# Page-number load and spread over the partitions: one transposed DMA and a one-hot matmul in place of eight broadcast DMAs

A Trainium2 kernel in raw Bass, reviewed for correctness before it was run.

## The reference

~~~python
import jax, jax.numpy as jnp
from jax import lax
import numpy as np
D_MODEL = 1024
BATCH = 1
SEQ = 256
DEPTH = 1
DEC_BATCH = 8
DEC_SEQ = 1
PAST_LEN = 2048
PAGE_SIZE = 128
HEAD_DIM = 64
ATT_HEADS = 8
ATT_W = ATT_HEADS * HEAD_DIM
MEM_HEADS = 4
MEM_W = MEM_HEADS * HEAD_DIM
CONV_W = D_MODEL // 4
MIX_W = ATT_W + CONV_W + MEM_W
PROJ_W = 3 * ATT_W + MEM_W + 3 * CONV_W
N_MEM = 256
CONV_K = 3
MOBA_BLOCK = 256
MOBA_TOPK = 3
Q_BLOCK = 128
N_EXPERTS = 32
TOP_K = 4
D_FF = D_MODEL
SWIGLU_LIMIT = 7.0
SWIGLU_ALPHA = 1.702
EXPERT_BLOCK = 128
LN_EPS = 1e-5
DN_ALPHA = (2 * DEPTH) ** 0.25
DN_BETA = (8 * DEPTH) ** -0.25
kernel_name = 'moba_shortconv_memxattn_moe_step'
def _layernorm(x, g, b):
    xf = x.astype(jnp.float32)
    xc = xf - jnp.mean(xf, -1, keepdims=True)
    var = jnp.mean(xc * xc, -1, keepdims=True)
    return (xc * lax.rsqrt(var + LN_EPS) * g.astype(jnp.float32) + b.astype(jnp.float32)).astype(x.dtype)
def _rms(x):
    xf = x.astype(jnp.float32)
    return (xf * lax.rsqrt(jnp.mean(xf * xf, -1, keepdims=True) + LN_EPS)).astype(x.dtype)
def _alibi_slopes():
    return 2.0 ** (-8.0 * jnp.arange(1, ATT_HEADS + 1, dtype=jnp.float32) / ATT_HEADS)
def _pad_to_blocks(parts):
    length = sum(p.shape[1] for p in parts)
    pad = (-length) % MOBA_BLOCK
    parts = list(parts)
    if pad:
        p0 = parts[0]
        parts.append(jnp.zeros((p0.shape[0], pad) + p0.shape[2:], p0.dtype))
    return jnp.concatenate(parts, axis=1) if len(parts) > 1 else parts[0]
def _moba_attention(q, k, v, q_start, slopes):
    B, Sq, H, hd = q.shape
    NB = k.shape[1] // MOBA_BLOCK
    kblk = k.reshape(B, NB, MOBA_BLOCK, H, hd)
    vblk = v.reshape(B, NB, MOBA_BLOCK, H, hd)
    kmean = jnp.mean(kblk.astype(jnp.float32), axis=2)
    qc_len = Q_BLOCK if Sq % Q_BLOCK == 0 else Sq
    n_chunks = Sq // qc_len
    n_sel = min(MOBA_TOPK, NB)
    scale = hd ** -0.5
    head_idx = jnp.arange(H)[:, None, None]
    slot_rank = jnp.arange(n_sel)
    offs = jnp.arange(MOBA_BLOCK)
    def chunk(args):
        qc, b, c = args
        pos = q_start + c * qc_len + jnp.arange(qc_len)
        own = pos // MOBA_BLOCK
        gate = jnp.einsum('qhd,nhd->hqn', qc.astype(jnp.float32), kmean[b])
        gate = jnp.where(jnp.arange(NB)[None, None, :] < own[None, :, None], gate, -jnp.inf)
        _, sel = lax.top_k(gate, n_sel)
        own_b = jnp.broadcast_to(own[None, :, None], (H, qc_len, 1)).astype(sel.dtype)
        blocks = jnp.concatenate([sel, own_b], axis=-1)
        ksel = kblk[b][blocks, :, head_idx, :]
        vsel = vblk[b][blocks, :, head_idx, :]
        key_pos = blocks[..., None] * MOBA_BLOCK + offs
        slot_ok = jnp.concatenate([slot_rank[None, :] < own[:, None], jnp.ones((qc_len, 1), bool)], axis=-1)
        valid = slot_ok[None, :, :, None] & (key_pos <= pos[None, :, None, None])
        dist = (pos[None, :, None, None] - key_pos).astype(jnp.float32)
        logits = jnp.einsum('qhd,hqnkd->hqnk', qc, ksel, preferred_element_type=jnp.float32) * scale - slopes[:, None, None, None] * dist
        probs = jax.nn.softmax(jnp.where(valid, logits, -jnp.inf), axis=(-2, -1))
        return jnp.einsum('hqnk,hqnkd->qhd', probs.astype(vsel.dtype), vsel)
    idx = jnp.arange(B * n_chunks)
    out = lax.map(chunk, (q.reshape(B * n_chunks, qc_len, H, hd), idx // n_chunks, idx % n_chunks))
    return out.reshape(B, Sq, H, hd)
def _mem_attention(q, mem_k, mem_v):
    logits = jnp.einsum('bthd,bmhd->bhtm', q, mem_k, preferred_element_type=jnp.float32) * (HEAD_DIM ** -0.5)
    probs = jax.nn.softmax(logits, axis=-1)
    return jnp.einsum('bhtm,bmhd->bthd', probs.astype(mem_v.dtype), mem_v)
def _short_conv(u, prev, w):
    T = u.shape[1]
    up = jnp.concatenate([prev.astype(u.dtype), u], axis=1)
    y = sum(w[i] * up[:, i:i + T] for i in range(CONV_K))
    return y, up[:, T:]
def _project(x, w_in):
    B, T, _ = x.shape
    p = x @ w_in
    cuts = [ATT_W, 2 * ATT_W, 3 * ATT_W, 3 * ATT_W + MEM_W, 3 * ATT_W + MEM_W + CONV_W, 3 * ATT_W + MEM_W + 2 * CONV_W]
    q, k, v, qm, gb, gc, h = jnp.split(p, cuts, axis=-1)
    heads = lambda t, n: t.reshape(B, T, n, HEAD_DIM)
    return heads(q, ATT_HEADS), heads(k, ATT_HEADS), heads(v, ATT_HEADS), heads(qm, MEM_HEADS), gb, gc, h
def _moe(x, w_router, b_router, w_gate_up, b_gate_up, w_down, b_down):
    D = x.shape[-1]
    xt = x.reshape(-1, D)
    N = xt.shape[0]
    M = N * TOP_K
    logits = (xt @ w_router).astype(jnp.float32) + b_router.astype(jnp.float32)
    top_v, top_e = lax.top_k(logits, TOP_K)
    gate_w = jax.nn.softmax(top_v, axis=-1)
    flat_e = top_e.reshape(M)
    order = jnp.argsort(flat_e)
    e_s = flat_e[order]
    tok_s = order // TOP_K
    w_s = gate_w.reshape(M)[order]
    counts = jnp.bincount(flat_e, length=N_EXPERTS)
    padded = (counts + EXPERT_BLOCK - 1) // EXPERT_BLOCK * EXPERT_BLOCK
    pad_end = jnp.cumsum(padded)
    pad_start = pad_end - padded
    start = jnp.cumsum(counts) - counts
    dest = pad_start[e_s] + jnp.arange(M) - start[e_s]
    n_blocks = (M + N_EXPERTS * (EXPERT_BLOCK - 1) + EXPERT_BLOCK - 1) // EXPERT_BLOCK
    buf = jnp.zeros((n_blocks * EXPERT_BLOCK, D), xt.dtype).at[dest].set(xt[tok_s])
    block_e = jnp.minimum(jnp.searchsorted(pad_end, jnp.arange(n_blocks) * EXPERT_BLOCK, side='right'), N_EXPERTS - 1)
    def expert_block(args):
        xb, e = args
        gu = xb @ w_gate_up[e] + b_gate_up[e]
        g, u = jnp.split(gu, 2, axis=-1)
        g = jnp.minimum(g, SWIGLU_LIMIT)
        u = jnp.clip(u, -SWIGLU_LIMIT, SWIGLU_LIMIT)
        hid = (u + 1.0) * g * jax.nn.sigmoid(SWIGLU_ALPHA * g)
        return hid @ w_down[e] + b_down[e]
    out = lax.map(expert_block, (buf.reshape(n_blocks, EXPERT_BLOCK, D), block_e)).reshape(n_blocks * EXPERT_BLOCK, D)
    y = jax.ops.segment_sum(out[dest] * w_s[:, None].astype(out.dtype), tok_s, num_segments=N)
    return y.reshape(x.shape)
def _finish(x, o_att, o_conv, o_mem, g_mix, w_out, ln1_g, ln1_b, w_router, b_router, w_gate_up, b_gate_up, w_down, b_down, ln2_g, ln2_b):
    B, T, _ = x.shape
    mix = jnp.concatenate([_rms(o_att.reshape(B, T, ATT_W)), _rms(o_conv), _rms(o_mem.reshape(B, T, MEM_W))], axis=-1) * g_mix
    x1 = _layernorm(DN_ALPHA * x + mix @ w_out, ln1_g, ln1_b)
    return _layernorm(DN_ALPHA * x1 + _moe(x1, w_router, b_router, w_gate_up, b_gate_up, w_down, b_down), ln2_g, ln2_b)
def setup_inputs(seed: int = 0) -> dict:
    key = jax.random.key(seed)
    ks = jax.random.split(key, 24)
    n_pages = PAST_LEN // PAGE_SIZE
    n_used = DEC_BATCH * n_pages
    n_phys = n_used + max(1, n_used // 4)
    f32 = jnp.float32
    nrm = lambda k, shape, s: jax.random.normal(k, shape, f32) * s
    x_prompt = nrm(ks[0], (BATCH, SEQ, D_MODEL), 1.0)
    x_sample = nrm(ks[1], (DEC_BATCH, DEC_SEQ, D_MODEL), 1.0)
    cache_k = nrm(ks[2], (DEPTH, n_phys, PAGE_SIZE, ATT_HEADS, HEAD_DIM), 1.0)
    cache_v = nrm(ks[3], (DEPTH, n_phys, PAGE_SIZE, ATT_HEADS, HEAD_DIM), DN_BETA)
    cache_mem_k = nrm(ks[4], (DEPTH, DEC_BATCH, N_MEM, MEM_HEADS, HEAD_DIM), 1.0)
    cache_mem_v = nrm(ks[5], (DEPTH, DEC_BATCH, N_MEM, MEM_HEADS, HEAD_DIM), 1.0)
    state_conv = nrm(ks[6], (DEPTH, DEC_BATCH, CONV_K - 1, CONV_W), 1.0)
    page_table = jax.random.permutation(ks[7], n_phys)[:n_used].reshape(DEC_BATCH, n_pages).astype(jnp.int32)
    mem_prompt = nrm(ks[8], (BATCH, N_MEM, D_MODEL), 1.0)
    w_in = nrm(ks[9], (DEPTH, D_MODEL, PROJ_W), D_MODEL ** -0.5)
    w_in = w_in.at[:, :, 2 * ATT_W:3 * ATT_W].multiply(DN_BETA)
    w_mem_kv = nrm(ks[10], (DEPTH, D_MODEL, 2 * MEM_W), D_MODEL ** -0.5)
    w_conv = nrm(ks[11], (DEPTH, CONV_K, CONV_W), CONV_K ** -0.5)
    g_mix = 1.0 + nrm(ks[12], (DEPTH, MIX_W), 0.02)
    w_out = nrm(ks[13], (DEPTH, MIX_W, D_MODEL), MIX_W ** -0.5 * DN_BETA)
    ln1_g = 1.0 + nrm(ks[14], (DEPTH, D_MODEL), 0.02)
    ln1_b = nrm(ks[15], (DEPTH, D_MODEL), 0.02)
    w_router = nrm(ks[16], (DEPTH, D_MODEL, N_EXPERTS), D_MODEL ** -0.5)
    b_router = nrm(ks[17], (DEPTH, N_EXPERTS), 0.01)
    w_gate_up = nrm(ks[18], (DEPTH, N_EXPERTS, D_MODEL, 2 * D_FF), D_MODEL ** -0.5 * DN_BETA)
    b_gate_up = nrm(ks[19], (DEPTH, N_EXPERTS, 2 * D_FF), 0.01)
    w_down = nrm(ks[20], (DEPTH, N_EXPERTS, D_FF, D_MODEL), D_FF ** -0.5 * DN_BETA)
    b_down = nrm(ks[21], (DEPTH, N_EXPERTS, D_MODEL), 0.01)
    ln2_g = 1.0 + nrm(ks[22], (DEPTH, D_MODEL), 0.02)
    ln2_b = nrm(ks[23], (DEPTH, D_MODEL), 0.02)
    return {'x_prompt': x_prompt, 'x_sample': x_sample, 'cache_k': cache_k, 'cache_v': cache_v,
            'cache_mem_k': cache_mem_k, 'cache_mem_v': cache_mem_v, 'state_conv': state_conv,
            'page_table': page_table, 'mem_prompt': mem_prompt, 'w_in': w_in, 'w_mem_kv': w_mem_kv,
            'w_conv': w_conv, 'g_mix': g_mix, 'w_out': w_out, 'ln1_g': ln1_g, 'ln1_b': ln1_b,
            'w_router': w_router, 'b_router': b_router, 'w_gate_up': w_gate_up, 'b_gate_up': b_gate_up,
            'w_down': w_down, 'b_down': b_down, 'ln2_g': ln2_g, 'ln2_b': ln2_b}
def reference(x_prompt, x_sample, cache_k, cache_v, cache_mem_k, cache_mem_v, state_conv, page_table, mem_prompt,
              w_in, w_mem_kv, w_conv, g_mix, w_out, ln1_g, ln1_b, w_router, b_router, w_gate_up, b_gate_up,
              w_down, b_down, ln2_g, ln2_b):
    slopes = _alibi_slopes()
    past_len = page_table.shape[1] * PAGE_SIZE
    hp, hs = x_prompt, x_sample
    Bp = hp.shape[0]
    Bs = hs.shape[0]
    kp_rows, vp_rows, conv_p, memk_p, memv_p, ks_rows, vs_rows, conv_s = [], [], [], [], [], [], [], []
    for l in range(DEPTH):
        ffn = (g_mix[l], w_out[l], ln1_g[l], ln1_b[l], w_router[l], b_router[l], w_gate_up[l], b_gate_up[l],
               w_down[l], b_down[l], ln2_g[l], ln2_b[l])
        q, k, v, qm, gb, gc, h = _project(hp, w_in[l])
        o_att = _moba_attention(q, _pad_to_blocks([k]), _pad_to_blocks([v]), 0, slopes)
        mk, mv = jnp.split(mem_prompt @ w_mem_kv[l], 2, axis=-1)
        mk = mk.reshape(Bp, N_MEM, MEM_HEADS, HEAD_DIM)
        mv = mv.reshape(Bp, N_MEM, MEM_HEADS, HEAD_DIM)
        o_mem = _mem_attention(qm, mk, mv)
        cz, c_state = _short_conv(gc * h, jnp.zeros((Bp, CONV_K - 1, CONV_W), hp.dtype), w_conv[l])
        hp = _finish(hp, o_att, gb * cz, o_mem, *ffn)
        kp_rows.append(k)
        vp_rows.append(v)
        conv_p.append(c_state)
        memk_p.append(mk)
        memv_p.append(mv)
        q, k, v, qm, gb, gc, h = _project(hs, w_in[l])
        rows = (Bs, past_len, ATT_HEADS, HEAD_DIM)
        k_all = _pad_to_blocks([cache_k[l, page_table].reshape(rows), k])
        v_all = _pad_to_blocks([cache_v[l, page_table].reshape(rows), v])
        o_att = _moba_attention(q, k_all, v_all, past_len, slopes)
        o_mem = _mem_attention(qm, cache_mem_k[l], cache_mem_v[l])
        cz, c_state = _short_conv(gc * h, state_conv[l], w_conv[l])
        hs = _finish(hs, o_att, gb * cz, o_mem, *ffn)
        ks_rows.append(k)
        vs_rows.append(v)
        conv_s.append(c_state)
    return (hp, hs, jnp.stack(kp_rows), jnp.stack(vp_rows), jnp.stack(conv_p), jnp.stack(memk_p), jnp.stack(memv_p),
            jnp.stack(ks_rows), jnp.stack(vs_rows), jnp.stack(conv_s))
_drawn_inputs = setup_inputs
def setup_inputs(seed=0):
    import zlib
    import numpy as np
    out = dict(_drawn_inputs(seed))
    spreads = {}
    factors = {'g_mix': 10.314,
     'b_router': 21.952,
     'b_gate_up': 26.204,
     'b_down': 8.0,
     'ln2_g': 7.633,
     'ln2_b': 8.018}
    for name, (base, spread) in spreads.items():
        noise = np.random.default_rng([zlib.crc32(name.encode()), seed]).standard_normal(out[name].shape)
        drawn = base * np.exp(spread * noise) if base else spread * noise
        out[name] = __import__('jax').numpy.asarray(drawn.astype(out[name].dtype))
    for name, factor in factors.items():
        out[name] = (out[name] * factor).astype(out[name].dtype)
    return out
~~~

## The kernel before

This version passed the check below.

Parts that the change does not touch are left out, as marked.

~~~python
from contextlib import ExitStack
import concourse.bass as bass
from concourse import mybir
ALU = mybir.AluOpType
ACT = mybir.ActivationFunctionType
AX = mybir.AxisListType
F32 = mybir.dt.float32
BF16 = mybir.dt.bfloat16
I32 = mybir.dt.int32
U32 = mybir.dt.uint32
BIG = 1.0e30
PARTS = 128
class Counter:
    def __init__(self, sem):
        self.sem, self.n = sem, 0
    def on(self, instruction):
        instruction.then_inc(self.sem, 1)
        self.n += 1
        return self.n
def layer_kernel(nc, x_prompt, x_sample, cache_k, cache_v, cache_mem_k, cache_mem_v, state_conv, page_table,
                 mem_prompt, w_in, w_mem_kv, w_conv, g_mix, w_out, ln1_g, ln1_b, w_router, b_router,
                 w_gate_up, b_gate_up, w_down, b_down, ln2_g, ln2_b,
                 y_prompt, y_sample, k_prompt, v_prompt, conv_prompt, mem_k_prompt, mem_v_prompt,
                 k_sample, v_sample, conv_sample):
    D = x_prompt.shape[2]
    NP = x_prompt.shape[1]
    NS = x_sample.shape[0]
    T = NP + NS
    KC = D // PARTS
    HD = 64
    HEADS = cache_k.shape[3]
    MHEADS = cache_mem_k.shape[3]
    AW = HEADS * HD
    MW = MHEADS * HD
    NMEM = mem_prompt.shape[1]
    PAGES = page_table.shape[1]
    NPHYS = cache_k.shape[1]
    PAST = PAGES * PARTS
    BLK = 256
    NBLK = PAST // BLK
    PC = w_in.shape[2] // PARTS
    E = w_router.shape[2]
    FF = w_down.shape[2]
    TOPK = 4
    SLOTS = 32
    PAIR = 2 * SLOTS
    GROUPS = PARTS // SLOTS
    MAX_BLOCKS = E + (T * TOPK) // (SLOTS + 1)
    ENTRIES = MAX_BLOCKS + 2
    STEPS = 1 + T // SLOTS
    HALF = D // 2
    QUARTER = D // 4
    DK = FF // (2 * PARTS)
    QSCALE = HD ** -0.5
    ALPHA = 2.0 ** 0.25
    EPS = 1e-5
    LIMIT = 7.0
    SW_ALPHA = 1.702
    ROWS = NS * HEADS
    MROWS = NS * MHEADS
    assert ROWS == 64 and NP == 256 and PARTS == page_table.shape[1] * NS and PC == 20
    CQ, CK, CV, CM, CB, CC, CH = 0, 4, 8, 12, 14, 16, 18
    OATT, OCONV, OMEM = 0, 4, 6
    ctx = ExitStack()
    with ctx:
        def sb(name, shape, dt=F32):
            return ctx.enter_context(nc.sbuf_tensor(name, shape, dt))
        def sem(name):
            return ctx.enter_context(nc.semaphore(name))
        CONSTS, SMALLS = 1330, 912
        gate_up_w = sb("gate_up_w", [PARTS, KC, 2 * FF])
        down_w = sb("down_w", [PARTS, KC, D])
        ring = [sb("ring_a", [PARTS, PAGES * AW]), sb("ring_b", [PARTS, PAGES * AW])]
        x_rows = sb("x_rows", [PARTS, 3, D])
        x_cols = sb("x_cols", [PARTS, KC, T])
        work = sb("work", [PARTS, 2 * KC * NMEM])
        consts = sb("consts", [PARTS, CONSTS])
        small = sb("small", [PARTS, SMALLS])
        page_of = sb("page_of", [PARTS, NS], I32)
        page_row = sb("page_row", [PARTS, 2 * NS], I32)
        topi = sb("topi", [PARTS, 3, 8], U32)
        seli = sb("seli", [ROWS, 8], U32)
        rowi = sb("rowi", [PARTS, 9], I32)
        k_turned_b = sb("k_turned_b", [PARTS, AW])
        block_expert = sb("block_expert", [1, ENTRIES], I32)
        last_block = sb("last_block", [1, E], I32)
        n_blocks = sb("n_blocks", [1, 2], I32)
        bank = [ctx.enter_context(nc.psum_tensor(f"bank{i}", [PARTS, 512], F32))[:, :] for i in range(8)]
        used = {"c": 0, "s": 0}
        def const(n, rows=PARTS):
            a = used["c"]
# ... lines 92 to 100 left out
        RA, RB = ring
# ... lines 102 to 106 left out
        at_scores = at
        scores = down_flat[:, at:at + PAGES * ROWS].rearrange("p (g r) -> p g r", g=PAGES)
        at += PAGES * ROWS
        mem_cols = down_flat[:, at:at + 4 * NMEM].rearrange("p (j t) -> p j t", j=4)
        stage = down_flat[:, at:at + 4 * NMEM]
# ... lines 112 to 126 left out
        w_o = gate_up_w[:, 4:8, :].rearrange("p s (u n) -> p (s u) n", u=2)
        mem_rows = work[:, 0:2 * D].rearrange("p (c d) -> p c d", c=2)
        mem_x = work[:, 2 * D:2 * D + KC * NMEM].rearrange("p (k t) -> p k t", k=KC)
        k_rows = work[:, 0:2 * AW].rearrange("p (c d) -> p c d", c=2)
        v_rows = work[:, 2 * AW:4 * AW].rearrange("p (c d) -> p c d", c=2)
        mkv_rows = work[:, 4 * AW:6 * AW].rearrange("p (c d) -> p c d", c=2)
        probs = work[:, 6 * AW:8 * AW].rearrange("p (b k) -> p b k", b=2)
        probs_t = work[:, 0:AW]
        k_turned = [work[:, AW:2 * AW], k_turned_b]
        o_masked = v_rows
        sample_parts = v_rows
        mem_probs = probs[0:MROWS, 1, NMEM:2 * NMEM]
        o_cols = x_cols
        bias_left = down_flat[0:3 * E, 0:2 * FF + D]
        bias_up = work[0:3 * E, 0:FF].bitcast(BF16)
        bias_down = work[0:3 * E, 6 * AW:6 * AW + D // 2].bitcast(BF16)
        expert_sum = RA[:, 2 * FF + D:2 * FF + D + KC * T].rearrange("p (j t) -> p j t", j=KC)
        ln2_gain, ln2_bias = RA[:, 6 * D:7 * D], RA[:, 7 * D:8 * D]
        rb = {"n": 0}
        def part_b(n, rows=PARTS):
            a = rb["n"]
            rb["n"] += n
            assert rb["n"] <= PAGES * AW
            return RB[0:rows, a:a + n]
        xg = part_b(HALF)
# ... lines 152 to 174 left out
        last_hot = const(1, 3 * E).bitcast(BF16)[:, 0:1]
        row_f = const(9)
        hot_chunk = const(4 * HEADS).rearrange("p (j h) -> p j h", j=4)
        q_head_cols = const(4 * NS * HEADS).rearrange("p (j b h) -> p j b h", j=4, b=NS)
# ... lines 179 to 190 left out
        g_cols = scratch(KC)
        page_f = scratch(NS)
        page_rows_f = scratch(2 * NS).rearrange("p (b i) -> p b i", b=NS)
        w_cols = scratch(6).rearrange("p (j i) -> p j i", j=2)
# ... lines 195 to 218 left out
        max8 = scratch(24).rearrange("p (c k) -> p c k", c=3)
        topf = scratch(24).rearrange("p (c k) -> p c k", c=3)
        w4 = scratch(3 * TOPK).rearrange("p (c k) -> p c k", c=3)
        w4s = scratch(3)
        chosen = part_b(3 * E // 2).bitcast(BF16).rearrange("p (c e) -> p c e", c=3)
        iota32 = scratch(E)
        nb = scratch(E)
        ends = scratch(E)
        starts = scratch(E)
        slots_g = part_b(3 * E).rearrange("p (c e) -> p c e", c=3)
        slot4 = scratch(3 * TOPK).rearrange("p (c k) -> p c k", c=3)
        slot_id = scratch(PAIR)
        logit_parts = work[:, 7 * AW:7 * AW + NP]
        rms_p = work[:, 6 * AW:6 * AW + 3 * NP].rearrange("p (s t) -> p s t", s=3)
        w_r = work[:, 4 * AW:4 * AW + KC * E].rearrange("p (k e) -> p k e", k=KC)
        expert_range = work[0:3 * E, 5 * AW:5 * AW + 2]
        block_id = work[0:3 * E, 5 * AW + 200:5 * AW + 201]
        block_ge = work[0:3 * E, 5 * AW + 264:5 * AW + 265]
        bias_hot = [work[0:3 * E, 5 * AW + 100 + i:5 * AW + 101 + i].bitcast(BF16)[:, 0:1] for i in range(2)]
        block_iota = work[0:1, 5 * AW + 300:5 * AW + 300 + ENTRIES]
        block_ef = work[0:1, 5 * AW + 400:5 * AW + 400 + ENTRIES]
        assert 400 + ENTRIES <= 512
        x_in, mem_in, pages_in, smalls_in = sem("x_in"), sem("mem_in"), sem("pages_in"), sem("smalls_in")
        w_q_in, w_k_in, w_v_in, w_m_in = sem("w_q_in"), sem("w_k_in"), sem("w_v_in"), sem("w_m_in")
        w_ch_in, w_mem_in, w_out_in, ln1_in = sem("w_ch_in"), sem("w_mem_in"), sem("w_out_in"), sem("ln1_in")
# ... lines 244 to 270 left out
        table_ready, parts_ready = sem("block_table"), sem("sample_parts")
        parts_copied, hot_ready, hot_used = sem("sample_parts_copied"), sem("slots_hot"), sem("slots_used")
        gat_ready, gat_copied, xgt_ready = sem("gathered"), sem("gathered_copied"), sem("gathered_turned")
        xgt_copied, gu_used = sem("gathered_turned_copied"), sem("gate_up_tiles_used")
        g_ready, sg_ready, hd_ready = sem("gate_clamped"), sem("sigmoid"), sem("hidden")
        hdt_ready, hdt_copied, gu_read = sem("hidden_turned"), sem("hidden_turned_copied"), sem("gate_up_read")
        dn_used, dn_copied, step_a = sem("down_tiles_used"), sem("down_copied"), sem("slot_equal")
        step_b, step_c, step_d = sem("slot_id_next"), sem("block_id_next"), sem("block_at_start")
        up_ready, bias_hot_ready, table_iota = sem("up_times_gate"), sem("bias_row_hot"), sem("block_numbers")
        rows_stored, conv_stored, y_ready = sem("key_value_rows_stored"), sem("conv_stored"), sem("y_ready")
        out_done, fin_sq, fin_rt = sem("outputs_stored"), sem("final_squares"), sem("final_root")
        gained, page_turned, page_copied = sem("final_rows_gained"), sem("page_turned"), sem("page_copied")
        page_scored, page_kept, q_cols_ready = sem("page_scored"), sem("page_scores_kept"), sem("query_columns")
        lgt_ready, lgt_copied, lgt_ones = sem("logit_parts"), sem("logit_parts_copied"), sem("logit_selector")
        inverse_ready, prompt_logits_read = sem("sample_rms_inverse"), sem("prompt_logits_read")
        ring_in = [[sem("ring_a_low_in"), sem("ring_a_high_in")], [sem("ring_b_low_in"), sem("ring_b_high_in")]]
        gu_in = [sem(f"gate_up_in{k}") for k in range(KC)]
        dn_in = [sem(f"down_in{k}") for k in range(DK)]
        dve_n, pool_n = Counter(sem("dve_step")), Counter(sem("pool_step"))
        tiles = ([("small", i) for i in range(3)] + [("xt", k) for k in range(KC)] + [("proj", CQ + j) for j in range(4)] +
                 [("qs", 0)] + [("proj", CC + j) for j in range(4)] + [("mt", k) for k in range(KC)] +
                 [("mkv", j) for j in range(4)] + [("proj", CK + j) for j in range(8)] +
                 [("proj", CM + j) for j in range(4)] + [("qms", 0)] +
                 [("kr", 0), ("kr", 1), ("vr", 0), ("vr", 1), ("ks", 0), ("vs", 0), ("mr", 0), ("mr", 1)])
        tile_no = {t: i for i, t in enumerate(tiles)}
        SPREAD_AFTER = {("qs", 0): (0, 1), ("mkv", 3): (2,), ("proj", CK + 4): (3,), ("proj", CM + 1): (4,)}
        units = [(True, h) for h in range(MHEADS)] + [(False, h) for h in range(HEADS)]
        NU = len(units)
        SCORE_SLOTS = 2 * NS
        FIRST_SLOT = 9
        TURN_FROM, TURN_PAGES = 5, 2
        TURNED = (NS - TURN_FROM) * 2 * TURN_PAGES
# ... lines 303 to 306 left out
        SPREAD_BEFORE_UNIT = {max(0, 4 * b - 3 - 2 * FIRST_SLOT): b for b in range(5, NS)}
        K_HALF = [1, 1] + [b % 2 for b in range(2, NS)]
# ... lines 309 to 312 left out
        MEM_BANK = [bank[4], bank[1], bank[0], bank[1]]
        MEMORY_AFTER = 1
        def keys_total(b):
            return 16 * K_HALF[:b + 1].count(K_HALF[b])
        def columns_of(pe, b):
            pe.wait_ge(om_ready, b + 1)
            for j in range(4):
                last = pe.matmul(bank[5][:, 320 + j * NS + b:321 + j * NS + b], o_masked[:, b % 2, j * PARTS:(j + 1) * PARTS],
                                 ones[:, 0:1], start=True, stop=True)
            last.then_inc(oc_ready, 1)
        def ln_square(c):
            return gate_up_w[:, 0, 0:D]
        block = ctx.enter_context(nc.Block())
        @block.sync
        def _(sp):
            sp.dma_start(x_rows[:, 0:2, :], x_prompt[0].rearrange("(c p) d -> p c d", p=PARTS)).then_inc(x_in, 16)
            sp.dma_start(x_rows[0:NS, 2, :], x_sample[:, 0, :]).then_inc(x_in, 16)
            with nc.allow_non_contiguous_dma(reason="page numbers, one a partition"):
                for b in range(NS):
                    sp.dma_start(page_of[:, b:b + 1],
                                 page_table[b].unsqueeze(1).broadcast_to([PAGES, PARTS // PAGES])).then_inc(pages_in, 16)
            w_in_k = w_in[0].rearrange("(k p) n -> p k n", p=PARTS)
            sp.dma_start(w_in_a[:, :, 0:512], w_in_k[:, :, 0:512]).then_inc(w_q_in, 16)
            sp.dma_start(w_in_b, w_in_k[:, :, 2048:2560]).then_inc(w_ch_in, 16)
            sp.dma_start(mem_rows, mem_prompt[0].rearrange("(c p) d -> p c d", p=PARTS)).then_inc(mem_in, 16)
            sp.dma_start(w_mem, w_mem_kv[0].rearrange("(k p) n -> p k n", p=PARTS)).then_inc(w_mem_in, 16)
            sp.wait_ge(ring_in[1][1], 16)
            sp.dma_start(w_in_a[:, :, 512:1024], w_in_k[:, :, 512:1024]).then_inc(w_k_in, 16)
            sp.wait_ge(ring_in[1][1], 32)
            sp.dma_start(w_in_a[:, :, 1024:1536], w_in_k[:, :, 1024:1536]).then_inc(w_v_in, 16)
            sp.dma_start(w_in_a[:, :, 1536:2048], w_in_k[:, :, 1536:2048]).then_inc(w_m_in, 16)
            sp.wait_ge(tile_ready, tile_no[("proj", CB + 1)] + 1)
            sp.wait_ge(k_scored, 2 * NS - 5)
# ... lines 346 to 380 left out
            sp.wait_ge(table_ready, 1)
            with sp.Fori(1, E) as e:
                last = sp.value_load(last_block[0:1, bass.ds(e - 1, 1)], min_val=0, max_val=MAX_BLOCKS - 1)
                for k in range(KC):
# ... lines 385 to 399 left out
        def _(pe):
            def tile_wait(i):
                if i >= 4:
                    pe.wait_ge(tile_copied, i - 3)
            def copied(t):
                pe.wait_ge(tile_copied, tile_no[t] + 1)
            def spread(b):
                if b >= 2:
                    pe.wait_ge(k_scored, 2 * (b - 1))
                pe.matmul(bank[6 + b % 2][:, :], row_pick(b), q_new, start=True, stop=True).then_inc(qb_ready, 1)
            def row_pick(b):
                return ident[0:NS, b:b + 1].broadcast_to([NS, PARTS])
            pe.wait_ge(eye_ready, 1)
            for i, (kind, n) in enumerate(tiles):
                out = bank[i % 4]
                tile_wait(i)
                if kind == "small":
                    if n == 0:
                        pe.wait_ge(smalls_in, 48)
                        last = pe.transpose(out[:, 0:KC], stage[0:KC, 0:PARTS], ident[0:KC, 0:KC])
                    elif n == 1:
                        for j in range(2):
                            last = pe.transpose(out[:, j * 3:j * 3 + 3], stage[0:3, 256 + j * 128:384 + j * 128], ident[0:3, 0:3])
                    else:
                        for j in range(2):
                            last = pe.transpose(out[:, j * 16:j * 16 + 16], stage[0:16, 512 + j * 128:640 + j * 128],
# ... lines 426 to 462 left out
                for b in SPREAD_AFTER.get((kind, n), ()):
                    copied(("qs", 0))
                    spread(b)
            def turn_page(m):
                slot = 2 * TURN_FROM + m // TURN_PAGES
                b, part = slot // 2, slot % 2
                g = (part + 1) * PAGES // 2 - TURN_PAGES + m % TURN_PAGES
                if m % TURN_PAGES == 0:
                    pe.wait_ge(ring_in[K_HALF[b]][part], keys_total(b))
# ... lines 472 to 487 left out
            for i in range(NU + 2):
                if i in SPREAD_BEFORE_UNIT:
                    spread(SPREAD_BEFORE_UNIT[i])
                if i < NU:
                    mem, h = units[i]
# ... lines 493 to 496 left out
                    for c in range(2):
                        out = bank[0][:, c * NP:(c + 1) * NP]
                        q = p_cols[p:p + HD, (CM if mem else CQ) + h // 2, c * PARTS:(c + 1) * PARTS]
                        last = pe.matmul(out, q, k, start=True, stop=mem)
                        if not mem:
                            if i == MHEADS:
                                pe.wait_ge(eyes_ready, 1)
                            last = pe.matmul(out, head_slope_eye[:, h, :], dist[:, PARTS * (1 - c):PARTS * (3 - c)],
                                             start=False, stop=True)
                    last.then_inc(sc_ready, 1)
                if 1 <= i <= NU:
# ... lines 508 to 534 left out
            pe.wait_ge(so_ready, 1)
            pe.matmul(bank[5][0:ROWS, 511:512], so_spread, ones[0:NS, 0:1], start=True, stop=True).then_inc(own_ready, 1)
            pe.wait_ge(k_scored, SCORE_SLOTS)
            pe.wait_ge(page_kept, NS - TURN_FROM)
# ... lines 539 to 621 left out
            for b in range(NS):
# ... lines 623 to 626 left out
                for g in range(PAGES):
                    if g % (PAGES // 2) == 0:
                        if g:
                            last.then_inc(unit_read, 1)
                        pe.wait_ge(ring_in[b % 2][g // (PAGES // 2)], ring_total(b))
                    grp = g % 4
                    last = pe.matmul(out[32 * grp:32 * grp + 32, :], scores[:, g, cols],
                                     ring[b % 2][:, g * AW:(g + 1) * AW], start=(g < 4), stop=(g >= PAGES - 4 and grp > 0))
                last.then_inc(unit_read, 1)
                if b == 0:
                    pe.wait_ge(po_copied, 1)
                pe.matmul(out[0:32, :], po_new[:, cols], v_new, start=False, stop=True).then_inc(pv_done, 1)
                if b == 1:
                    pe.wait_ge(rt_ready, 1)
# ... lines 641 to 694 left out
            pe.matmul(counts, ones_b, c1, start=False, stop=False)
            pe.matmul(counts, ones_b[0:NS, :], c2, start=False, stop=True).then_inc(cnt_ready, 1)
            pe.wait_ge(rp_ready, 1)
            for a, row in enumerate((starts, ends)):
# ... lines 699 to 744 left out
            def down(n, hot, e):
                pe.wait_ge(hdt_copied, n + 1)
                pe.wait_ge(dn_copied, n + 1)
                for h in range(2):
                    last = pe.matmul(p_down[h * PAIR:h * PAIR + SLOTS, :], hot.broadcast_to([3 * E, SLOTS]),
                                     bias_down[:, h * HALF:(h + 1) * HALF], start=True, stop=False)
                last.then_inc(hot_used, 1)
                for k in range(DK):
# ... lines 753 to 760 left out
            def add_pair(m, t):
                pe.wait_ge(sum_added, 8 * m + (2 * t + 2))
                for h in range(2):
                    parts = slice(h * PAIR, (h + 1) * PAIR)
                    last = pe.matmul(bank[6 + h][:, 0:T], out_rows[parts, t * PARTS:(t + 1) * PARTS],
                                     slot_weight_t[parts, 0:T], start=True, stop=True)
                last.then_inc(sum_ready, 1)
            gather(0)
# ... lines 769 to 777 left out
            turn_weights(0, 0, 0)
            with pe.Fori(0, MAX_BLOCKS // 2) as q:
                for side in (1, 0):
                    i, d = q * 2 + (2 - side), q * 2 + (1 - side)
                    with pe.If(i < count):
                        e_down = pe.value_load(block_expert[0:1, bass.ds(d, 1)], min_val=0, max_val=E - 1)
                        e_up = pe.value_load(block_expert[0:1, bass.ds(i, 1)], min_val=0, max_val=E - 1)
# ... lines 785 to 803 left out
                        turn_weights(i, pair, side)
                    with pe.Else():
                        pass
            turn_hidden(last_no)
# ... lines 808 to 815 left out
                add_pair(count, t)
            for c in range(3):
                rows = PARTS if c < 2 else NS
                for t in range(4):
                    if c == 0:
                        pe.wait_ge(sum_added, count * 8 + (2 * t + 4))
                    for h in range(2):
                        last = pe.transpose(bank[2 * c + h][0:rows, t * PARTS:(t + 1) * PARTS],
                                            expert_sum[:, 4 * h + t, c * PARTS:c * PARTS + rows], ident[:, :])
                last.then_inc(moe_ready, 1)
        @block.scalar
        def _(act):
            act.dma_start(stage[0:KC, 0:PARTS], g_mix[0].rearrange("(j p) -> j p", p=PARTS)).then_inc(smalls_in, 16)
            act.dma_start(stage[0:3, 256:512], w_conv[0]).then_inc(smalls_in, 16)
            act.dma_start(stage[0:2 * NS, 512:768], state_conv[0].rearrange("b r c -> (b r) c")).then_inc(smalls_in, 16)
            for i, (kind, n) in enumerate(tiles):
                src = bank[i % 4]
                act.wait_ge(tile_ready, i + 1)
                scale = 1.0
                if kind == "small":
                    dst, src = ((g_cols, src[:, 0:KC]), (w_cols, src[:, 0:6].rearrange("p (j i) -> p j i", j=2)),
                                (s_cols, src[:, 0:32].rearrange("p (j b r) -> p j b r", j=2, b=NS)))[n]
                elif kind == "xt":
                    dst, src = x_cols[:, n, :], src[:, 0:T]
                elif kind == "proj":
# ... lines 841 to 894 left out
            for b in range(TURN_FROM, NS):
                src = bank[3][:, (b - TURN_FROM) * wide:(b - TURN_FROM + 1) * wide]
                dst = scores[:, :, b * HEADS:(b + 1) * HEADS].rearrange("p (c j) r -> p c j r", c=2)
                act.activation(dst[:, :, PAGES // 2 - TURN_PAGES:, :],
                               src.rearrange("p (c j r) -> p c j r", c=2, j=TURN_PAGES), ACT.Copy).then_inc(page_kept, 1)
            def layernorm_root(n, rows, c):
# ... lines 901 to 994 left out
            sigmoid(0)
            with act.Fori(0, MAX_BLOCKS // 2) as q:
                for side in (1, 0):
                    i, d = q * 2 + (2 - side), q * 2 + (1 - side)
                    with act.If(i < count):
                        copy_hidden(d)
                        copy_weights(d)
# ... lines 1002 to 1005 left out
                        if side == 1:
                            copy_turned(q + 2)
                    with act.Else():
                        pass
            copy_hidden(last_no)
# ... lines 1011 to 1018 left out
                act.activation(ln_s[0:rows, c, 4:5], ln_s[0:rows, c, 3:4], ACT.Sqrt, bias=eps[0:rows], scale=1.0 / D)\
                   .then_inc(fin_rt, 1)
        @block.gpsimd
        def _(pool):
            def step(instruction):
                pool.wait_ge(pool_n.sem, pool_n.on(instruction))
            def iota(dst, pattern, base=0, cm=0):
                return pool.iota(dst, pattern, base=base, channel_multiplier=cm, allow_small_or_imprecise_dtypes=True)
            step(pool.memset(ident, 0.0))
            pool.affine_select(ident, ident, [[-1, PARTS]], ALU.not_equal, 1.0, base=0, channel_multiplier=1)\
                .then_inc(eye_ready, 1)
            pool.iota(rowi[:, 0:1], [[1, 1]], base=0, channel_multiplier=1).then_inc(rowi_ready, 1)
            pool.memset(ones, 1.0)
            step(pool.memset(tri, 1.0))
            step(pool.affine_select(tri, tri, [[1, PARTS]], ALU.is_ge, 0.0, base=-1, channel_multiplier=-1))
            pool.memset(ones_b, 1.0)
            step(pool.tensor_copy(tri_b, tri))
            pool.memset(eps, EPS)
            iota(iota8, [[1, 8]])
            for h in range(HEADS):
                pool.memset(slope8[:, h:h + 1], 2.0 ** (-8.0 * (h + 1) / HEADS))
            step(iota(dist, [[-1, 3 * PARTS]], base=PARTS, cm=1))
            step(pool.affine_select(dist, dist, [[-1, 3 * PARTS]], ALU.is_ge, BIG, base=PARTS, channel_multiplier=1))
            step(pool.memset(delta8, 1.0))
            step(pool.affine_select(delta8, delta8, [[1, NS], [0, HEADS]], ALU.is_equal, 0.0, base=0, channel_multiplier=-1))
            pool.memset(lg.rearrange("p c e -> p (c e)"), 0.0)
            iota(iota32, [[1, E]])
# ... lines 1046 to 1049 left out
            cache_row = "n (r t) h d -> (n r) (t h d)"
            rows_k = cache_k[0].rearrange(cache_row, r=2 * PARTS // PAGES)
            rows_v = cache_v[0].rearrange(cache_row, r=2 * PARTS // PAGES)
            def load_part(rows, b, half, part):
                width = PAGES * AW // 2
                pool.indirect_dma_start(ring[half][:, part * width:(part + 1) * width], None, rows,
                                        bass.IndirectOffsetOnAxis(ap=page_row[:, 2 * b + part:2 * b + part + 1], axis=0),
                                        bounds_check=2 * NPHYS * (PARTS // PAGES) - 1).then_inc(ring_in[half][part], 16)
            def load_keys(b):
                for part in range(2):
# ... lines 1060 to 1074 left out
            load_keys(NS - 2)
            iota(logits, [[1, PAGES], [PAGES, PARTS]], base=-PAST).then_inc(logits_iota, 1)
            u = p_cols[:, CC:CC + 2, :]
            step(pool.tensor_tensor(u, u, p_cols[:, CH:CH + 2, :], ALU.mult))
# ... lines 1079 to 1096 left out
            for j in range(2):
                cols = slice(j * PARTS, (j + 1) * PARTS)
                with nc.allow_non_contiguous_dma(reason="two rows of the convolution state"):
                    pool.dma_start(conv_prompt[0, 0][:, cols].rearrange("r p -> p r"), u[:, j, NP - 2:NP]).then_inc(conv_stored, 16)
                    pool.dma_start(conv_sample[0, :, 1, cols].rearrange("b p -> p b"), u[:, j, NP:T]).then_inc(conv_stored, 16)
            def load_router():
                pool.wait_ge(pv_ready, NU)
                iota(block_iota, [[1, ENTRIES]]).then_inc(table_iota, 1)
                with nc.allow_non_contiguous_dma(reason="rows of 128 bytes"):
                    pool.dma_start(w_r, w_router[0].rearrange("(k p) e -> p k e", p=PARTS)).then_inc(router_in, 16)
                pool.dma_start(br_row, b_router[0][None, :].broadcast_to([PARTS, E])).then_inc(router_in, 16)
# ... lines 1108 to 1118 left out
        def _(dve):
            def step(instruction):
                dve.wait_ge(dve_n.sem, dve_n.on(instruction))
            dve.wait_ge(rowi_ready, 1)
            step(dve.tensor_scalar(rowi[:, 1:2], rowi[:, 0:1], HEADS - 1, None, ALU.bitwise_and))
            step(dve.tensor_scalar(rowi[:, 2:3], rowi[:, 0:1], 3, 3, ALU.logical_shift_right, ALU.bitwise_and))
            step(dve.tensor_scalar(rowi[:, 3:4], rowi[:, 0:1], 5, None, ALU.logical_shift_right))
            step(dve.tensor_scalar(rowi[:, 4:5], rowi[:, 0:1], 3, None, ALU.bitwise_and))
            step(dve.tensor_scalar(rowi[:, 5:6], rowi[:, 0:1], 2, 7, ALU.logical_shift_right, ALU.bitwise_and))
            step(dve.tensor_scalar(rowi[:, 6:7], rowi[:, 0:1], 3, None, ALU.logical_shift_right))
            step(dve.tensor_scalar(rowi[:, 7:8], rowi[:, 0:1], 31, None, ALU.bitwise_and))
            step(dve.tensor_scalar(rowi[:, 8:9], rowi[:, 0:1], 6, None, ALU.logical_shift_right))
            step(dve.tensor_copy(row_f, rowi[:, :]))
            dve.wait_ge(pages_in, 16 * NS)
            step(dve.tensor_copy(page_f, page_of[:, :]))
            step(dve.tensor_scalar(page_f, page_f, float(PARTS // PAGES), row_f[:, 1:2], ALU.mult, ALU.add))
            for i in range(2):
                step(dve.tensor_scalar(page_rows_f[:, :, i], page_f, 2.0, float(i), ALU.mult, ALU.add))
            dve.tensor_copy(page_row[:, :], page_rows_f.rearrange("p b i -> p (b i)")).then_inc(page_rows_ready, 1)
            dve.wait_ge(const_ready, 1)
            step(dve.tensor_scalar(hot8, iota8, row_f[:, 1:2], None, ALU.is_equal))
            step(dve.tensor_tensor(slope8, slope8, hot8, ALU.mult))
            step(dve.tensor_reduce(slope, slope8, AX.X, ALU.add))
            step(dve.tensor_scalar(row_sel, iota8[:, 0:4], row_f[:, 2:3], None, ALU.is_equal))
            step(dve.tensor_scalar(sum_groups, iota8, 32.0 - NS, row_f[:, 7:8], ALU.add, ALU.is_equal))
            step(dve.tensor_scalar(grp_sel, iota8[:, 0:4], row_f[:, 3:4], None, ALU.is_equal))
            step(dve.tensor_scalar(q_sel, iota8[:, 0:2], 4.0, row_f[:, 3:4], ALU.mult, ALU.add))
            step(dve.tensor_scalar(q_sel, q_sel, row_f[:, 5:6], None, ALU.is_equal))
            for q in range(2):
                step(dve.tensor_scalar(hot4[:, q, :], iota8[:, 0:MHEADS], row_f[:, 4:5], q_sel[:, q:q + 1],
                                       ALU.is_equal, ALU.mult))
            step(dve.tensor_scalar(dsel, iota8[0:ROWS], row_f[0:ROWS, 6:7], None, ALU.is_equal))
            step(dve.tensor_scalar(last_hot, row_f[0:3 * E, 7:8], float(E - 1), None, ALU.is_equal))
            dve.wait_ge(tile_copied, tile_no[("proj", CQ + 3)] + 1)
            for j in range(4):
                step(dve.tensor_scalar(hot_chunk[:, j, :], iota8, -2.0 * j, row_f[:, 8:9], ALU.add, ALU.is_equal))
                last = dve.tensor_tensor(q_head_cols[:, j], p_cols[:, CQ + j, NP:T].unsqueeze(2).broadcast_to([PARTS, NS, HEADS]),
                                         hot_chunk[:, j, :].unsqueeze(1).broadcast_to([PARTS, NS, HEADS]), ALU.mult)
            last.then_inc(q_cols_ready, 1)
            def score_keys(slot):
                b, part = slot // 2, slot % 2
                half, first = K_HALF[b], part * PAGES // 2
                n = PAGES // 2 - (TURN_PAGES if b >= TURN_FROM else 0)
                r = ring[half][:, first * AW:(first + n) * AW]
                dve.wait_ge(ring_in[half][part], keys_total(b))
                if part == 0:
                    dve.wait_ge(qb_ready, b + 1)
                pages_r = r.rearrange("p (g n) -> p g n", g=n)
                q = bank[6 + b % 2][:, :].unsqueeze(1).broadcast_to([PARTS, n, AW])
                step(dve.tensor_tensor(pages_r, pages_r, q, ALU.mult))
                unit_steps(2 * (slot - FIRST_SLOT) + 1)
                dve.tensor_reduce(scores[:, first:first + n, b * HEADS:(b + 1) * HEADS],
                                  r.rearrange("p (g h d) -> p g h d", g=n, h=HEADS), AX.X, ALU.add).then_inc(k_scored, 1)
            def unit_steps(i):
                n = i - 1
                if 0 <= n < NU:
# ... lines 1175 to 1178 left out
                    pn = probs[:, n % 2, :].rearrange("p (c k) -> p c k", c=2)
                    dve.tensor_tensor(pn, pn, row_inv[:, n % 2, :].unsqueeze(2).broadcast_to([PARTS, 2, NP]), ALU.mult)\
                       .then_inc(norm_done, 1)
                if 0 <= i < NU:
                    dve.wait_ge(sc_ready, i + 1)
                    dve.tensor_reduce(neg_max[:, i % 2, :], bank[0][:, :].rearrange("p (c k) -> p c k", c=2), AX.X,
                                      ALU.max, negate=True).then_inc(mx_ready, 1)
            for slot in range(SCORE_SLOTS):
                unit_steps(2 * (slot - FIRST_SLOT))
# ... lines 1188 to 1194 left out
            dve.tensor_tensor(so_spread.rearrange("p (b h) -> p b h", b=NS), delta8.rearrange("p (b h) -> p b h", b=NS),
                              so.unsqueeze(1).broadcast_to([NS, NS, HEADS]), ALU.mult).then_inc(so_ready, 1)
            def layernorm_center(c, banks, order):
                rows = PARTS if c < 2 else NS
# ... lines 1199 to 1231 left out
            for i in range(4):
                l = logits[:, i * 512:(i + 1) * 512]
                step(dve.scalar_tensor_tensor(l, l, slope[0:ROWS], bank[i][0:ROWS, :], ALU.mult, ALU.add))
            lb = logits.rearrange("p (j n q) -> p j n q", j=PAGES, n=NBLK)
            step(dve.tensor_tensor(lb, lb, pen.unsqueeze(1).unsqueeze(3).broadcast_to([ROWS, PAGES, NBLK, BLK // PAGES]),
                                   ALU.add))
# ... lines 1238 to 1273 left out
            dve.wait_ge(mm_ready, 1)
            dve.tensor_reduce(mstat[:, 0:1], bank[4][0:MROWS, 0:NMEM], AX.X, ALU.max, negate=True).then_inc(mm_max, 1)
            dve.wait_ge(mm_exp, 1)
            step(dve.reciprocal(mstat[:, 2:3], mstat[:, 1:2]))
# ... lines 1278 to 1312 left out
            dve.reciprocal(rms_s, rms_s).then_inc(inverse_ready, 1)
            dve.tensor_scalar(sum_logits, iota32, row_f[:, 7:8], None, ALU.is_equal).then_inc(lgt_ones, 1)
            dve.wait_ge(pv_done, NS)
            dve.wait_ge(unit_read, 2 * NS)
# ... lines 1317 to 1355 left out
            def slots(n):
# ... lines 1357 to 1360 left out
                dve.tensor_tensor(slot_eq, slot_id.unsqueeze(1).unsqueeze(1).broadcast_to([PARTS, 3, TOPK, PAIR]),
                                  slot4.unsqueeze(3).broadcast_to([PARTS, 3, TOPK, PAIR]), ALU.is_equal).then_inc(step_a, 1)
                dve.wait_ge(step_a, n + 1)
                dve.tensor_scalar(slot_id, slot_id, float(PAIR), None, ALU.add).then_inc(step_b, 1)
                dve.tensor_reduce(slot_hot, slot_eq.rearrange("p c k s -> p c s k"), AX.X, ALU.add).then_inc(hot_ready, 1)
            def slot_weights(n):
# ... lines 1367 to 1384 left out
            def bias_rows(n, side):
                dve.wait_ge(step_c, n + 1)
                dve.tensor_scalar(block_ge, block_id, expert_range[:, 0:1], None, ALU.is_ge).then_inc(step_d, 1)
                dve.wait_ge(step_d, n + 1)
                dve.scalar_tensor_tensor(bias_hot[side], block_id, expert_range[:, 1:2], block_ge, ALU.is_lt, ALU.mult)\
# ... lines 1390 to 1470 left out
_INS = ['x_prompt', 'x_sample', 'cache_k', 'cache_v', 'cache_mem_k', 'cache_mem_v', 'state_conv', 'page_table',
        'mem_prompt', 'w_in', 'w_mem_kv', 'w_conv', 'g_mix', 'w_out', 'ln1_g', 'ln1_b', 'w_router', 'b_router',
        'w_gate_up', 'b_gate_up', 'w_down', 'b_down', 'ln2_g', 'ln2_b']
def kernel(**inputs):
# ... lines 1475 to 1479 left out
    for name in _INS:
        a = np.ascontiguousarray(inputs[name])
        arrays[f"in_{name}"] = a
        args.append(nc.dram_tensor(f"in_{name}", a.shape, mybir.dt.from_np(a.dtype), kind="ExternalInput").ap())
# ... lines 1484 to 1487 left out
    for i, shape in enumerate(outs):
        args.append(nc.dram_tensor(f"out_{i}", shape, F32, kind="ExternalOutput").ap())
# ... lines 1490 to 1493 left out
~~~

## The change

The change shortens the path from the page table to the row numbers that the key and value gathers need. One small transposed DMA on the scalar queue replaces eight broadcast DMAs on the sync queue and brings the table in as [PAGES, NS]. The numbers are converted to fp32, and a matmul with a 0/1 matrix built on GpSimd repeats each page number over its eight partitions in PSUM. VectorE then forms the row numbers straight from PSUM, and the sync queue can start on the large weights sooner.

~~~diff
--- before.py
+++ after.py
@@ -75,9 +75,9 @@
         x_cols = sb("x_cols", [PARTS, KC, T])
         work = sb("work", [PARTS, 2 * KC * NMEM])
         consts = sb("consts", [PARTS, CONSTS])
         small = sb("small", [PARTS, SMALLS])
-        page_of = sb("page_of", [PARTS, NS], I32)
+        page_of = sb("page_of", [PAGES, NS], I32)
         page_row = sb("page_row", [PARTS, 2 * NS], I32)
         topi = sb("topi", [PARTS, 3, 8], U32)
         seli = sb("seli", [ROWS, 8], U32)
         rowi = sb("rowi", [PARTS, 9], I32)
@@ -227,8 +227,10 @@
         starts = scratch(E)
         slots_g = part_b(3 * E).rearrange("p (c e) -> p c e", c=3)
         slot4 = scratch(3 * TOPK).rearrange("p (c k) -> p c k", c=3)
         slot_id = scratch(PAIR)
+        page_hot = work[0:PAGES, 6 * AW:6 * AW + PARTS]
+        page_nos = work[0:PAGES, 6 * AW + PARTS:6 * AW + PARTS + NS]
         logit_parts = work[:, 7 * AW:7 * AW + NP]
         rms_p = work[:, 6 * AW:6 * AW + 3 * NP].rearrange("p (s t) -> p s t", s=3)
         w_r = work[:, 4 * AW:4 * AW + KC * E].rearrange("p (k e) -> p k e", k=KC)
         expert_range = work[0:3 * E, 5 * AW:5 * AW + 2]
@@ -279,8 +281,9 @@
         up_ready, bias_hot_ready, table_iota = sem("up_times_gate"), sem("bias_row_hot"), sem("block_numbers")
         rows_stored, conv_stored, y_ready = sem("key_value_rows_stored"), sem("conv_stored"), sem("y_ready")
         out_done, fin_sq, fin_rt = sem("outputs_stored"), sem("final_squares"), sem("final_root")
         gained, page_turned, page_copied = sem("final_rows_gained"), sem("page_turned"), sem("page_copied")
+        page_hot_ready, page_f_ready, page_spread = sem("page_spreader"), sem("page_numbers"), sem("page_numbers_spread")
         page_scored, page_kept, q_cols_ready = sem("page_scored"), sem("page_scores_kept"), sem("query_columns")
         lgt_ready, lgt_copied, lgt_ones = sem("logit_parts"), sem("logit_parts_copied"), sem("logit_selector")
         inverse_ready, prompt_logits_read = sem("sample_rms_inverse"), sem("prompt_logits_read")
         ring_in = [[sem("ring_a_low_in"), sem("ring_a_high_in")], [sem("ring_b_low_in"), sem("ring_b_high_in")]]
@@ -326,12 +329,8 @@
         @block.sync
         def _(sp):
             sp.dma_start(x_rows[:, 0:2, :], x_prompt[0].rearrange("(c p) d -> p c d", p=PARTS)).then_inc(x_in, 16)
             sp.dma_start(x_rows[0:NS, 2, :], x_sample[:, 0, :]).then_inc(x_in, 16)
-            with nc.allow_non_contiguous_dma(reason="page numbers, one a partition"):
-                for b in range(NS):
-                    sp.dma_start(page_of[:, b:b + 1],
-                                 page_table[b].unsqueeze(1).broadcast_to([PAGES, PARTS // PAGES])).then_inc(pages_in, 16)
             w_in_k = w_in[0].rearrange("(k p) n -> p k n", p=PARTS)
             sp.dma_start(w_in_a[:, :, 0:512], w_in_k[:, :, 0:512]).then_inc(w_q_in, 16)
             sp.dma_start(w_in_b, w_in_k[:, :, 2048:2560]).then_inc(w_ch_in, 16)
             sp.dma_start(mem_rows, mem_prompt[0].rearrange("(c p) d -> p c d", p=PARTS)).then_inc(mem_in, 16)
@@ -409,8 +408,11 @@
                 pe.matmul(bank[6 + b % 2][:, :], row_pick(b), q_new, start=True, stop=True).then_inc(qb_ready, 1)
             def row_pick(b):
                 return ident[0:NS, b:b + 1].broadcast_to([NS, PARTS])
             pe.wait_ge(eye_ready, 1)
+            pe.wait_ge(page_hot_ready, 1)
+            pe.wait_ge(page_f_ready, 1)
+            pe.matmul(bank[7][:, 0:NS], page_hot, page_nos, start=True, stop=True).then_inc(page_spread, 1)
             for i, (kind, n) in enumerate(tiles):
                 out = bank[i % 4]
                 tile_wait(i)
                 if kind == "small":
@@ -824,8 +826,10 @@
                                             expert_sum[:, 4 * h + t, c * PARTS:c * PARTS + rows], ident[:, :])
                 last.then_inc(moe_ready, 1)
         @block.scalar
         def _(act):
+            with nc.allow_non_contiguous_dma(reason="page numbers, turned"):
+                act.dma_start(page_of[:, :], page_table.rearrange("b g -> g b")).then_inc(pages_in, 16)
             act.dma_start(stage[0:KC, 0:PARTS], g_mix[0].rearrange("(j p) -> j p", p=PARTS)).then_inc(smalls_in, 16)
             act.dma_start(stage[0:3, 256:512], w_conv[0]).then_inc(smalls_in, 16)
             act.dma_start(stage[0:2 * NS, 512:768], state_conv[0].rearrange("b r c -> (b r) c")).then_inc(smalls_in, 16)
             for i, (kind, n) in enumerate(tiles):
@@ -1027,8 +1031,13 @@
             step(pool.memset(ident, 0.0))
             pool.affine_select(ident, ident, [[-1, PARTS]], ALU.not_equal, 1.0, base=0, channel_multiplier=1)\
                 .then_inc(eye_ready, 1)
             pool.iota(rowi[:, 0:1], [[1, 1]], base=0, channel_multiplier=1).then_inc(rowi_ready, 1)
+            step(pool.memset(page_hot, 1.0))
+            spread = PARTS // PAGES
+            step(pool.affine_select(page_hot, page_hot, [[1, PARTS]], ALU.is_ge, 0.0, base=0, channel_multiplier=-spread))
+            pool.affine_select(page_hot, page_hot, [[-1, PARTS]], ALU.is_ge, 0.0, base=spread - 1, channel_multiplier=spread)\
+                .then_inc(page_hot_ready, 1)
             pool.memset(ones, 1.0)
             step(pool.memset(tri, 1.0))
             step(pool.affine_select(tri, tri, [[1, PARTS]], ALU.is_ge, 0.0, base=-1, channel_multiplier=-1))
             pool.memset(ones_b, 1.0)
@@ -1128,11 +1137,12 @@
             step(dve.tensor_scalar(rowi[:, 6:7], rowi[:, 0:1], 3, None, ALU.logical_shift_right))
             step(dve.tensor_scalar(rowi[:, 7:8], rowi[:, 0:1], 31, None, ALU.bitwise_and))
             step(dve.tensor_scalar(rowi[:, 8:9], rowi[:, 0:1], 6, None, ALU.logical_shift_right))
             step(dve.tensor_copy(row_f, rowi[:, :]))
-            dve.wait_ge(pages_in, 16 * NS)
-            step(dve.tensor_copy(page_f, page_of[:, :]))
-            step(dve.tensor_scalar(page_f, page_f, float(PARTS // PAGES), row_f[:, 1:2], ALU.mult, ALU.add))
+            dve.wait_ge(pages_in, 16)
+            dve.tensor_copy(page_nos, page_of[:, :]).then_inc(page_f_ready, 1)
+            dve.wait_ge(page_spread, 1)
+            step(dve.tensor_scalar(page_f, bank[7][:, 0:NS], float(PARTS // PAGES), row_f[:, 1:2], ALU.mult, ALU.add))
             for i in range(2):
                 step(dve.tensor_scalar(page_rows_f[:, :, i], page_f, 2.0, float(i), ALU.mult, ALU.add))
             dve.tensor_copy(page_row[:, :], page_rows_f.rearrange("p b i -> p (b i)")).then_inc(page_rows_ready, 1)
             dve.wait_ge(const_ready, 1)
~~~

## The check

The check is the build for the chip, then a run in the instruction-level simulator with its race detector on. The run must end, and the outputs must be finite and agree with the reference within bounds. The ways it can end:

A. it passes
B. a data race: two accesses to the same memory (SBUF, PSUM or DRAM) that nothing orders, a PSUM bank conflict among them
C. a semaphore race: a wait that different increments can meet, or an increment or clear that is not ordered with a wait and can change what the wait sees
D. deadlock or hang: instructions wait on each other for ever, whether the build finds the cycle, the simulator stops, or the run times out
E. NaN or inf turns up in an output or on the way
F. wrong values: finite, but they differ from the reference by more than the check allows
G. a read of memory that was never written or still holds another tile's data, or an access out of bounds
H. the build refuses the kernel: no space, an operand or instruction that the hardware rules do not allow, or a check of the builder such as low-precision accumulation
I. the chip stops the program with an error

## The review, before the run

**Values and layout.** PAGES is 16, NS is 8 and `spread` is 8. The first `affine_select` keeps `i - 8p >= 0` and the second keeps `7 + 8p - i >= 0`, so `page_hot[p, i]` is 1 exactly when `i // 8 == p`.

The matmul has K=16, M=128, N=8 and gives `out[m, b] = page_table[b, m // 8]`, which is what the old broadcast DMAs placed. `row_f[:, 1:2]` is `p & 7` as before. Page numbers are below 160, so fp32 is exact.

**Operand rules.** Both matmul operands start at partition 0. The output is one part of one bank. The VectorE op has one PSUM tensor input and an SBUF pointer scalar. The strided DMA is inside `allow_non_contiguous_dma`, without a cast. All 128 x 8 words that are read have been written. Safe.

**Semaphores and progress.**
- `pages_in` gets 16 from one DMA, and the wait is now 16.
- `page_hot_ready`, `page_f_ready` and `page_spread` each have one increment and one wait at 1.
- GpSimd waits only on its own steps before `page_hot_ready`.
- VectorE needs `rowi_ready` and the DMA, then TensorE answers with `page_spread`. There is no cycle.

**The borrowed `work` columns.** `page_hot` and `page_nos` occupy columns 3072 to 3207 of partitions 0 to 15. `mem_x` covers 2048 to 4095. ScalarE writes it only after the `mt` tiles, whose `tile_ready` increments follow the spreading matmul on TensorE. `mem_rows` ends at 2048. GpSimd and VectorE both hand over to TensorE by semaphore. Safe.

**`page_hot` on GpSimd.** The memset and the first select are wrapped in `step`, and the last one signals TensorE. Safe.

**Bank 7.** This place deserves the least trust. TensorE writes `bank[7][:, 0:NS]` and signals `page_spread`. VectorE then reads it in `step(dve.tensor_scalar(page_f, bank[7][:, 0:NS], ...))`.

The next writer is `spread(1)`, which writes `bank[6 + b % 2][:, :]`, all 512 columns of bank 7. It runs straight after tile `("qs", 0)`, because `SPREAD_AFTER` maps that tile to `(0, 1)`.

`spread` waits on VectorE only under `if b >= 2`. For b = 1 the visible waits are these:
- `eye_ready` and `page_hot_ready`, from GpSimd.
- `page_f_ready`, from the VectorE copy that comes before the bank read.
- The tile loop's `tile_copied`, from ScalarE, plus input DMA semaphores.

ScalarE's tile copies wait on `tile_ready`, from TensorE itself. The query weights and x are loaded by SP with no wait on VectorE. The first SP wait that follows the page gathers is `ring_in[1][1]`, ahead of the key weights, and those are used only after `qs`.

The first VectorE signals that follow the read are the `dve_step` increment, `page_rows_ready`, `q_cols_ready` and `k_scored`. Nothing shown feeds any of them into TensorE before `spread(1)`. `q_cols_ready` serves the page turning, which is defined after the tile loop.

In time the read should come first: it needs about one small DMA, while `qs` stands behind a 2 MB weight load and 15 tiles. That is timing, not ordering. A detector that follows semaphores sees a PSUM read on VectorE and a later TensorE write of the same columns with no edge between them. The Trainium skill's page "PSUM — Partial Sum Buffer" says that the chip does not arbitrate such accesses, and that semaphores must guard a bank.

Before the change bank 7 had no earlier user, so b = 1 needed no wait. The new use brings the need for one, such as a TensorE wait on `page_rows_ready` before `spread(1)`. The remaining hope is a wait on VectorE in the unshown part of the tile loop, or a detector that reports only accesses overlapping in time.

**Other banks.** The tiles use banks 0 to 3 and `spread(0)` uses bank 6, so neither meets the new read.

Chances: A 0.23, B 0.68, C 0.01, D 0.02, E 0.005, F 0.015, G 0.01, H 0.025, I 0.005.

Forecast: B

## The result

The version failed with a data race.

~~~text
PsumBankConflict: PSUM bank conflict (core 0): PE WRITE(bank7) and the earlier DVE READ(bank7) both use PSUM bank 7, partitions 0-31, and nothing orders them: the earlier instruction is DVE instruction #11 and engine PE is only synchronized with DVE instructions through #10. Two engines may not access one 2048-byte PSUM bank within the same 32-partition quadrant at the same time, reads included and whether or not their bytes overlap (here partitions 0-127 on DVE and 0-127 on PE): the bank is one single-ported RAM per partition and the hardware does not arbitrate. On trn2 the NEFF runs to completion and NRT reports TRAINIUM_NC_ERROR_TYPE_PSUM_COLLISION (NRT_EXEC_COMPLETED_WITH_ERR, code 1004), a colliding read can return corrupted data and a colliding Activation or DVE write is mostly dropped; measured for every pairing of a PE write, an Activation read or write and a DVE read or write in one block, clean across quadrants and across banks. Order the two with a semaphore wait, or put them on different banks. (neuron-cc's scheduler fences such pairs, in a pass concourse does not run; Tile serializes the accesses to each PSUM bank.)
Prior Instruction I-2602 : DVE TensorScalarPtr wait:S[page_numbers_spread]>=1 out=[dt.float32@small_set+8:[[912, 128], [1, 8]]] in=[dt.float32@bank7_set:[[512, 128], [1, 8]], 8, dt.float32@consts_set+908:[[1330, 128], [1, 1]]] op0=AluOpType.mult reverse0=False op1=AluOpType.add reverse1=False apply_transpose=False is_tensor_scalar_addr=False is_scalar_tensor_tensor=False is_tensor_tensor_scan=False negate_second_output=False  update:S[dve_step]++1
Current Instruction I-334 :  PE Matmult wait:S[tile_copied]>=16 out=[dt.float32@bank7_set:[[512, 128], [1, 512]]] in=[dt.float32@down_w_set+7328:[[8192, 8], [1, 512]], dt.float32@consts_set+1:[[1330, 8], [0, 128]]] start_tensor_calc=True stop_tensor_calc=True tile_size=(32, 128) tile_position=(0, 0)  update:S[query_spread]++1
~~~

## The repair

A later version passed the same check. Against the failing version:

~~~diff
--- before.py
+++ after.py
@@ -397,18 +397,20 @@
             sp.wait_ge(conv_stored, 16 * 4)
         @block.tensor
         def _(pe):
             def tile_wait(i):
                 if i >= 4:
                     pe.wait_ge(tile_copied, i - 3)
             def copied(t):
                 pe.wait_ge(tile_copied, tile_no[t] + 1)
             def spread(b):
+                if b == 1:
+                    pe.wait_ge(page_rows_ready, 1)
                 if b >= 2:
                     pe.wait_ge(k_scored, 2 * (b - 1))
                 pe.matmul(bank[6 + b % 2][:, :], row_pick(b), q_new, start=True, stop=True).then_inc(qb_ready, 1)
             def row_pick(b):
                 return ident[0:NS, b:b + 1].broadcast_to([NS, PARTS])
             pe.wait_ge(eye_ready, 1)
             pe.wait_ge(page_hot_ready, 1)
             pe.wait_ge(page_f_ready, 1)
             pe.matmul(bank[7][:, 0:NS], page_hot, page_nos, start=True, stop=True).then_inc(page_spread, 1)
~~~

## Why

The fault is a new use of PSUM bank 7 whose end nothing signals to TensorE before the bank's next user.

The change makes TensorE write the spread page numbers with `pe.matmul(bank[7][:, 0:NS], page_hot, page_nos, start=True, stop=True).then_inc(page_spread, 1)`. VectorE then reads them with `step(dve.tensor_scalar(page_f, bank[7][:, 0:NS], float(PARTS // PAGES), row_f[:, 1:2], ALU.mult, ALU.add))`. `page_spread` orders the write before the read. The opposite direction, the read before the next write, has no semaphore.

The next write is `spread(1)`. `SPREAD_AFTER` gives `("qs", 0): (0, 1)`, and `bank[6 + b % 2][:, :]` is bank 7 for b = 1. The function waits on `k_scored` only `if b >= 2`, so the one wait placed at the call for b = 1 is `copied(("qs", 0))`.

The tool's numbers fit this count:
- In code order VectorE issues eight `rowi` ops (1 to 8), the copy to `row_f` (9), the copy to `page_nos` (10) and the bank 7 read (11). The read is "DVE instruction #11".
- TensorE's wait on `page_f_ready` covers instruction 10, the `page_nos` copy. Hence "only synchronized with DVE instructions through #10".
- The tiles before `qs` are 3 small, 8 `xt` and 4 `proj`, so `tile_no[("qs", 0)]` is 15 and the wait is `S[tile_copied]>=16`.
- The flagged matmul's stationary operand starts one element into `consts_set`. That fits `ident[0:NS, b:b + 1]` with b = 1, and the output is all 512 columns.

The read raises only `dve_step`, on which its own engine waits. `tile_copied` comes from ScalarE, whose copies follow `tile_ready` from TensorE, and the message shows that no VectorE step past #10 had reached TensorE by then. Before the change, b = 1 was bank 7's first use, so the missing wait was harmless.

The repair adds two lines to `spread`: `if b == 1:` and `pe.wait_ge(page_rows_ready, 1)`. `page_rows_ready` is raised by the copy into `page_row`, which VectorE issues after the bank 7 read. Each op between them is wrapped in `step`, so the read has completed before that copy starts. The wait is therefore a real ordering edge, not a way of quieting the detector.

It adds no cycle: TensorE issues the `page_spread` matmul before the tile loop, and VectorE needs nothing later from TensorE to raise `page_rows_ready`. Later odd values of b follow `spread(1)` on the same engine. `spread(0)` uses bank 6 and needs no such wait.

The whole repair is this wait, and the version with it passed. That also shows that the one-hot matrix, the new counts and the borrowed `work` columns were sound enough for the check. The report says the read was the earlier access; it does not show that any value was wrong in the failing run. Putting the page numbers in another bank would be the other remedy the message names; it was not run, and that bank's next user would need the same check.

## On a chip

The hazard is real on a chip if the two accesses overlap or the write lands first. The Trainium skill's PSUM page says that a TensorE write meeting a VectorE read in one bank and quadrant is not arbitrated, raises `PSUM_COLLISION`, and mostly gives the reader wrong data, which here could mean wrong gather rows. By the code the read is likely to finish long before `spread(1)`, which stands behind a 2 MB weight load and 16 tiles, so many chip runs might show nothing; none was made.

## The review in hindsight

The forecast was right, and so was the place. The deciding step was to ask who writes bank 7 after the new read, and to see that for b = 1 "`spread` waits on VectorE only under `if b >= 2`". Listing the first signals that VectorE raises after the read, and finding none that TensorE waits on before `spread(1)`, completed it.

The review also noticed that `page_f_ready` comes from the copy before the read, which is the tool's "through #10". The wait it proposed, on `page_rows_ready` before `spread(1)`, is the one the repair adds. It kept timing apart from ordering and so did not take the likely early read as a guard. There is no real flaw to name.

## What to carry to other kernels

When a change borrows a PSUM bank for an early step, find the bank's next user on another engine, reader or writer, and check that a semaphore raised once the borrowed read has completed reaches that user. A first use that formerly needed no wait, like `if b >= 2` here, loses its exemption once the bank has an earlier user. A signal from the instruction before the read does not cover the read, and a long expected gap in time is not an order.
